# A change to a kernel

A Trainium2 kernel in Tile. Each change is traced through the code before it is run; then its result is given, and at the end why.

## The inputs

From the reference program:

~~~python
D_MODEL = 1024
BATCH = 1
SEQ = 512
DEPTH = 2
D_PLE = 256
D_LRU = 3 * D_MODEL // 4
D_RET = 3 * D_MODEL // 4
D_SGU = D_MODEL // 2
D_MIX = D_LRU + D_RET + D_SGU
LRU_BLOCKS = 8
LRU_BLOCK_DIM = D_LRU // LRU_BLOCKS
CONV_WIDTH = 4
LRU_C = 8.0
RET_HEADS = 6
RET_HEAD_DIM = D_RET // RET_HEADS
RET_CHUNK = 128
ROPE_BASE = 10000.0
SGU_GROUPS = 4
SGU_GROUP_DIM = D_SGU // SGU_GROUPS
SGU_CHUNK = 128
D_IN = 2 * D_LRU + 4 * D_RET + 3 * D_SGU
EPS = 1e-6
kernel_name = "hymba_lru_retention_sgu_trunk"
_first_inputs = setup_inputs
_narrow_inputs = setup_inputs
~~~

The reference program's inputs, by name, type and shape:

~~~text
x: float32 [1, 512, 1024]
p: float32 [2, 1, 512, 256]
positions: int32 [1, 512]
mix_norm: float32 [2, 1024]
w_in: float32 [2, 1024, 6144]
lru_conv_w: float32 [2, 4, 768]
lru_conv_b: float32 [2, 768]
lru_w_a: float32 [2, 8, 96, 96]
lru_b_a: float32 [2, 768]
lru_w_x: float32 [2, 8, 96, 96]
lru_b_x: float32 [2, 768]
lru_lambda: float32 [2, 768]
ret_norm: float32 [2, 768]
sgu_ln_g: float32 [2, 512]
sgu_ln_b: float32 [2, 512]
sgu_w_s: float32 [2, 4, 128, 128]
sgu_b_s: float32 [2, 4, 128]
w_out: float32 [2, 2048, 1024]
ple_norm: float32 [2, 1024]
w_ple_gate: float32 [2, 1024, 1024]
w_ple_proj: float32 [2, 256, 1024]
final_norm: float32 [1024]
~~~

## The kernel

This version passes the check below.

~~~python
from collections import deque
from contextlib import ExitStack
import numpy as np
import concourse.bass as bass
import concourse.tile as tile
from concourse import mybir
from concourse._compat import with_exitstack
F32 = mybir.dt.float32
F32R = mybir.dt.float32r
I32 = mybir.dt.int32
AF = mybir.ActivationFunctionType
ALU = mybir.AluOpType
P = 128
DM, S, DEPTH = 1024, 512, 2
KD = DM // P
NH, DH = 6, 128
D_LRU, D_RET, D_SGU = 768, 768, 512
RET_DECAY = 1.0 - 2.0 ** (-5.0 - np.arange(6))
CHUNK_DECAY = [float(x) for x in RET_DECAY**128]
OFF = {"xl": 0, "gl": 768, "q": 1536, "k": 2304, "v": 3072, "gr": 3840, "u": 4608, "vs": 5120, "gs": 5632}
EPS = 1e-6
LB, NB = 96, 8
LRU_GROUPS = [(0, 1), (2, 3), (4, 5), (6, 7)]
FAST = (("W11", "x11", "X"), ("W21", "x12", "Z"), ("Ta", "u1", "Y"), ("Tc", "v2", "X"), ("Tb", "v3", "X"), ("W22", "u4", "Y"), ("Td", "x22", "X"))
FIRST = ("W11", "W21", "Ta")
RSQRT_MAGIC = 1597463007.0
ROUND = 12582912.0
V_MIX, V_PLE, V_FIN, V_CW, V_CB, V_BA, V_BX, V_LAM, V_RN = 0, 16, 32, 40, 88, 100, 116, 132, 148
V_LG, V_LB, NVEC = 160, 168, 176
LOOK = 4
WARM = 11
def plan():
    out = []
    for l in range(DEPTH):
        out += [(l, "in", OFF["xl"] + P * f, 1024) for f in range(6)]
        out += [(l, "fast", (name, c), 1024) for name, _, _ in FAST for c in range(2)]
        lg = [(l, "lg", g, 2 * LB * len(LRU_GROUPS[g])) for g in range(4)]
        for c in range(4):
            if c % 2 == 1:
                out += [lg[c // 2]]
            out += [(l, "in", OFF["u"] + P * c, 1024), (l, "in", OFF["gs"] + P * c, 1024)]
        out += [(l, "osg", 0, 1024), (l, "osg", 1, 1024), lg[2], (l, "osg", 2, 1024), (l, "osg", 3, 1024), lg[3]]
        for h in range(NH):
            if h == 4:
                out += [(l, "inv", (OFF["v"] + P * h, kh), 1024) for kh in range(2)]
            out += [(l, "in", OFF[n] + P * h, 1024) for n in ("k", "q", "gr")]
        out += [(l, "in", OFF["gl"] + P * f, 1024) for f in range(6)]
        for f in range(0, 8, 2):
            out += [(l, "oret", f, 768), (l, "oret", f + 1, 768), (l, "olru", f, 768), (l, "olru", f + 1, 768)]
        out += [(l, "p", 0, 1024)]
        for f in range(8):
            out += [(l, "gate", P * f, 1024)]
            if f % 4 == 0:
                out += [(l, "pp", f // 4, 1024)]
    return out
def blocks_of(chunk):
    l, kind, idx, n = chunk
    if kind != "fast":
        return [chunk]
    return [(l, "quad", (q, idx[1]), n) for q in {"Ta": ("W12",), "Tc": ("W22",), "Tb": ("W12", "W22"), "Td": ("W21",)}.get(idx[0], idx[:1])]
def stored():
    return list(dict.fromkeys(b for chunk in plan() for b in blocks_of(chunk)))
def rows(chunk):
    return LB if chunk[1] == "lg" else P
SLOTS = [
    {"y": range(0, 16), "uy": range(16, 32), "v": range(36, 40), "vs": range(32, 36), "xc": range(16, 20), "sgu": range(22, 30), "v45": (30, 31),
     "ret": list(range(22, 30)) + list(range(32, 36)), "lru": list(range(36, 40)) + list(range(16, 22)) + [30, 31], "p": range(32, 36)},
    {"y": range(16, 32), "uy": range(0, 16), "v": range(36, 40), "vs": range(32, 36), "xc": range(0, 4), "sgu": range(6, 14), "v45": (14, 15),
     "ret": list(range(6, 14)) + list(range(32, 36)), "lru": list(range(36, 40)) + list(range(0, 6)) + [14, 15], "p": range(0, 4)},
    {"y": range(0, 0)},
]
@with_exitstack
def trunk(ctx, tc, a):
    nc = tc.nc
    cp = ctx.enter_context(tc.tile_pool(name="cp", bufs=1))
    wp = ctx.enter_context(tc.tile_pool(name="wp", bufs=4))
    tp = ctx.enter_context(tc.tile_pool(name="tp", bufs=2))
    ps = ctx.enter_context(tc.tile_pool(name="ps", bufs=4, space=bass.MemoryType.PSUM))
    V, SC, G, T = nc.vector, nc.scalar, nc.gpsimd, nc.tensor
    def f32(t):
        return t.bitcast(F32)
    def slot_tiles(slots, name):
        return [cp.tile([P, S], F32, tag=f"a{s}", name=f"{name}{i}") for i, s in enumerate(slots)]
    def act_tiles(slots, name):
        t = [cp.tile([P, S], F32R, tag=f"a{s}", name=f"{name}{i}") for i, s in enumerate(slots)]
        return list(zip(t[0::2], t[1::2]))
    chunks = plan()
    at, offs = 0, {}
    for b in stored():
        offs[b] = at
        at += rows(b) * b[3]
    st = {"raw": 0, "cv": 0, "use": 0}
    raws, ready, sums = {}, {}, {}
    def halves(i, n):
        return [slice(0, n // 2), slice(n // 2, n)] if i < 2 else [slice(0, n)]
    def source(b):
        return a["wall"][offs[b] : offs[b] + rows(b) * b[3]].rearrange("(p c) -> p c", p=rows(b))
    def after(i):
        l, kind, idx, n = chunks[i]
        before = {"Ta": "W11", "Tc": "Ta", "Td": "Tc"}.get(idx[0]) if kind == "fast" else None
        return chunks.index((l, kind, (before, idx[1]), n)) if before else -1
    def emit_raw():
        i = st["raw"]
        l, kind, idx, n = chunks[i]
        m = rows(chunks[i])
        running = kind == "fast" and idx[0] in ("W11", "Ta", "Tc", "Td")
        if after(i) >= 0:
            r = sums[idx[1]]
        elif running:
            r = sums[idx[1]] = wp.tile([P, 1024], F32, tag="rawq", name=f"rawq{i}", bufs=2)
        else:
            r = wp.tile([P, 1024], F32, tag="raw", name=f"raw{i}")
        for k, b in enumerate(blocks_of(chunks[i])):
            if k or after(i) >= 0:
                G.dma_start(out=r, in_=source(b), accum_op=ALU.add)
            else:
                for c in halves(i, n):
                    nc.sync.dma_start(out=r[:m, c], in_=source(b)[:, c])
        raws[i] = r
        st["raw"] += 1
    def emit_cv():
        i = st["cv"]
        l, kind, idx, n = chunks[i]
        r = raws.pop(i)
        if kind == "p":
            x = act_tiles(SLOTS[l]["p"], f"p{l}_")
            for k in range(2):
                SC.copy(x[k][0], r[:, S * k : S * k + S])
                V.tensor_sub(x[k][1], r[:, S * k : S * k + S], f32(x[k][0]))
            ready[i] = x
        else:
            hi = wp.tile([P, 1024], F32R, tag="whi", name=f"whi{i}")
            lo = wp.tile([P, 1024], F32R, tag="wlo", name=f"wlo{i}")
            m = rows(chunks[i])
            for c in halves(i, n):
                if i < 2:
                    V.tensor_copy(hi[:m, c], r[:m, c])
                else:
                    SC.copy(hi[:m, c], r[:m, c])
                if kind == "in" and idx < OFF["gl"] and i > 3:
                    SC.activation(lo[:m, c], r[:m, c], AF.Copy, scale=-1.0)
                    G.dma_start(out=lo[:m, c], in_=source(chunks[i])[:, c], accum_op=ALU.add)
                else:
                    V.tensor_sub(lo[:m, c], r[:m, c], f32(hi[:m, c]))
            ready[i] = (hi, lo)
        st["cv"] += 1
    def prefetch(upto):
        while st["cv"] < min(upto, len(chunks)):
            while st["raw"] < min(st["cv"] + 3, len(chunks)) and after(st["raw"]) < st["cv"]:
                emit_raw()
            emit_cv()
    def take(l, kind, idx):
        i = st["use"]
        assert chunks[i][:3] == (l, kind, idx), (chunks[i], l, kind, idx)
        prefetch(i + 1)
        st["use"] += 1
        return ready.pop(i)
    bg = deque()
    side = []
    def step(pe, evict=None, look=LOOK, n_bg=3, pre=None):
        prefetch(st["use"] + look)
        pe()
        for e in side:
            e[0] -= 1
        while side and side[0][0] <= 0:
            side.pop(0)[1]()
        for _ in range(min(n_bg, len(bg))):
            bg.popleft()()
        if pre:
            pre()
        if evict:
            evict()
    def drain():
        while bg:
            bg.popleft()()
    def mm3(out, wh, wl, xh, xl, first, last, more=False):
        T.matmul(out, wh, xh, start=first, stop=False, skip_group_check=more)
        T.matmul(out, wh, xl, start=False, stop=False, skip_group_check=more)
        T.matmul(out, wl, xh, start=False, stop=last, skip_group_check=more)
    def bank(tag="mm", bufs=4, shape=(P, S), name="acc"):
        return ps.tile(list(shape), F32, tag=tag, name=name, bufs=bufs)
    cst = cp.tile([P, 4], F32, name="cst")
    V.memset(cst[:, 0:1], float(np.float32(np.pi / 2)))
    V.memset(cst[:, 1:2], 1e-34)
    SC.activation(cst[:, 2:3], cst[:, 0:1], AF.Square)
    vec = cp.tile([P, NVEC], F32, name="vec")
    nc.scalar.dma_start(out=vec, in_=a["vecs"])
    hT = cp.tile([P, KD, S], F32, name="hT")
    for d in range(KD):
        nc.sync.dma_start(out=hT[:, d, :], in_=a["xT"][:, d, :])
        if d < 2:
            emit_raw()
    spt = tp.tile([P, S], F32, tag="r0", name="spt")
    lam, *sp_tmp = [spt[:, 2 * NB * i : 2 * NB * i + 2 * NB] for i in range(5)]
    nc.sync.dma_start(out=lam, in_=a["vecs"][:, V_LAM : V_LAM + 2 * NB])
    ident = cp.tile([P, P], F32, name="ident")
    nc.sync.dma_start(out=ident, in_=a["ident"])
    inv = cp.tile([P, 2], F32, name="inv")
    nc.sync.dma_start(out=inv, in_=a["rope_c"])
    retc = cp.tile([P, 3 * NH], F32, name="retc")
    nc.sync.dma_start(out=retc, in_=a["ret_c"])
    cosT = cp.tile([P, S], F32, name="cosT")
    sinT = cp.tile([P, S], F32, name="sinT")
    posi = cosT.bitcast(I32)
    nc.sync.dma_start(out=posi, in_=a["positions"].partition_broadcast(P))
    ones = cp.tile([P, P], F32, name="ones")
    V.memset(ones, 1.0)
    mask = cp.tile([P, P], F32, name="mask")
    G.affine_select(mask, ones, pattern=[[1, P]], compare_op=ALU.is_ge, fill=0.0, base=0, channel_multiplier=-1)
    onesr = cp.tile([P, P], F32R, name="onesr")
    V.tensor_copy(onesr, ones)
    warm = bank("o", 1, name="warm")
    for _ in range(WARM):
        T.matmul(warm[:, :P], ones, ones, start=True, stop=True)
    def ret_c(i, h):
        return retc[:, NH * i + h : NH * i + h + 1]
    def col(base, i):
        return vec[:, base + i : base + i + 1]
    def rsqrt(v, n):
        y = tp.tile([P, n], F32, tag="rs_y", name="rs_y", bufs=4)
        t = tp.tile([P, n], F32, tag="rs_t", name="rs_t", bufs=4)
        V.tensor_scalar(y.bitcast(I32), v.bitcast(I32), -0.5, RSQRT_MAGIC, op0=ALU.mult, op1=ALU.add)
        for _ in range(3):
            V.tensor_mul(t, y, y)
            V.scalar_tensor_tensor(t, t, -0.5, v, op0=ALU.mult, op1=ALU.mult)
            V.scalar_tensor_tensor(y, t, 1.5, y, op0=ALU.add, op1=ALU.mult)
        return y
    nrm = {}
    def norm_tile(d, wbase, x):
        h = hT[:, d, :]
        if x is not None:
            SC.activation(x[d][0], h, AF.Copy, scale=col(wbase, d))
            V.scalar_tensor_tensor(x[d][1], h, col(wbase, d), f32(x[d][0]), op0=ALU.mult, op1=ALU.subtract)
        norm_square(d, slice(0, S))
    def norm_square(d, c):
        n = c.stop - c.start
        sq = tp.tile([P, S], F32, tag="sq", name=f"sq{d}")
        SC.activation(sq[:, :n], hT[:, d, c], AF.Square)
        if d == 0:
            nrm["acc"] = tp.tile([P, S], F32, tag="m2", name="nacc")
            nrm["sq0"] = sq
        elif d == 1:
            V.tensor_add(nrm["acc"], nrm["sq0"], sq)
        else:
            if n < S and d == KD - 1:
                nrm["last"] = sq
            else:
                (V if d == KD - 1 else G).tensor_add(nrm["acc"][:, c], nrm["acc"][:, c], sq[:, :n])
    def norm_stat(t0=0, nt=4, diag=True):
        v = tp.tile([P, nt], F32, tag="nv", name="nv")
        if diag:
            pst = bank("st", 1, (P, 4), name="nst")
            for t in range(nt):
                T.matmul(pst[:, t : t + 1], nrm["acc"][:, P * (t0 + t) : P * (t0 + t) + P], ones[:, 0:1], start=True, stop=True)
            V.tensor_scalar(v, pst, 1.0 / DM, EPS, op0=ALU.mult, op1=ALU.add)
        else:
            pst = [bank(tag, 1, (P, 1), name="nst" + tag) for tag in ("st", "o")]
            for t in range(nt):
                T.matmul(pst[t], nrm["acc"][:, P * (t0 + t) : P * (t0 + t) + P], ones[:, 0:1], start=True, stop=False)
            for t in range(nt):
                T.matmul(pst[t], nrm["last"][:, P * t : P * t + P], ones[:, 0:1], start=False, stop=True)
            for t in range(nt):
                V.tensor_scalar(v[:, t : t + 1], pst[t], 1.0 / DM, EPS, op0=ALU.mult, op1=ALU.add)
        r = rsqrt(v, nt)
        if not diag:
            return r
        rh = tp.tile([P, 4], F32R, tag="rh", name="rh")
        rl = tp.tile([P, 4], F32R, tag="rl", name="rl")
        V.tensor_copy(rh, r)
        V.tensor_sub(rl, r, f32(rh))
        nrm["dg"] = [tp.tile([P, S], F32R, tag=t, name="n" + t, bufs=b) for t, b in (("sgm", 1), ("sq", 2))]
        for x, dg in zip((rh, rl), nrm["dg"]):
            for t in range(4):
                V.tensor_scalar(dg[:, P * t : P * t + P], ident, f32(x)[:, t : t + 1], None, op0=ALU.mult)
        nrm["r"] = r
    def norm_bcast():
        R = bank("st", 1, name="nR")
        T.matmul(R, onesr, nrm["dg"][0], start=True, stop=False)
        T.matmul(R, onesr, nrm["dg"][1], start=False, stop=True)
        nrm["R"] = tp.tile([P, S], F32, tag="R", name="R", bufs=1)
        SC.copy(nrm["R"], R)
        rn = tp.tile([P, 8], F32, tag="rn", name="rn")
        V.tensor_copy(rn[:, 0:4], nrm["r"])
        V.tensor_mul(rn[:, 4:8], nrm["r"], nrm["r"])
        nrm["rn"] = rn
    def feat_steps(l, y, kinds, evicts, look=LOOK, n_bg=3, mid=None):
        accs = []
        def pe():
            ws = [take(l, *k) for k in kinds]
            for _ in kinds:
                accs.append(bank())
            for k in range(KD):
                for acc, (wh, wl) in zip(accs, ws):
                    mm3(acc, wh[:, P * k : P * k + P], wl[:, P * k : P * k + P], *y[k], k == 0, k == KD - 1)
            if mid:
                mid()
        step(pe, lambda: [e(acc) for e, acc in zip(evicts, accs)], look=look, n_bg=n_bg)
    def tok_steps(l, y, off, evict):
        ws = []
        for th in range(2):
            accs = []
            def pe():
                if not ws:
                    ws.extend([take(l, "inv", (off, 0)), take(l, "inv", (off, 1))])
                acc = bank(shape=(P, 2, 256))
                accs.append(acc)
                for j in range(2):
                    t = slice(P * (2 * th + j), P * (2 * th + j) + P)
                    for k in range(KD):
                        wh, wl = ws[k // 4]
                        c = slice(256 * (k % 4), 256 * (k % 4) + 256)
                        mm3(acc[:, j, :], y[k][0][:, t], y[k][1][:, t], wh[:, c], wl[:, c], k == 0, k == KD - 1)
            step(pe, lambda: evict(th, accs[0]), look=LOOK if th == 0 else LOOK - 2)
    def split_to(x, src, e=None):
        SC.copy(x[0], src)
        (e or V).tensor_sub(x[1], src, f32(x[0]))
    def silu_scaled(acc, name):
        x = tp.tile([P, S], F32, tag="sg", name=f"sx{name}", bufs=3)
        V.tensor_mul(x, acc, nrm["R"])
        SC.activation(x, x, AF.Silu)
        return x
    def parts(x, bits, n):
        out = []
        for _ in range(n):
            if x == 0.0:
                break
            e = np.floor(np.log2(x))
            q = 2.0 ** (e - bits + 1)
            h = np.floor(x / q) * q
            out.append(float(h))
            x -= h
        return out
    def rope_tables():
        ang = tp.tile([P, S], F32, tag="m2", name="ang")
        n1 = tp.tile([P, S], F32, tag="r0", name="n1")
        n2 = tp.tile([P, S], F32, tag="r1", name="n2")
        big = 2 * np.pi * 2.0**14
        c1 = parts(big, 9, 5)
        c2 = parts(2 * np.pi, 9, 5)
        tmp = tp.tile([P, S], F32, tag="m2", name="angt")
        p2 = float(np.float32(2 * np.pi))
        def red(n, c, out=ang, x=ang):
            return lambda: V.scalar_tensor_tensor(out, n, -c, x, op0=ALU.mult, op1=ALU.add)
        def first():
            V.tensor_copy(ang, posi)
            V.tensor_scalar(ang, ang, inv[:, 0:1], None, op0=ALU.mult)
        def rnd(n, m, x=ang):
            def f():
                V.tensor_scalar(n, x, float(1.0 / m), ROUND, op0=ALU.mult, op1=ALU.add)
                V.tensor_scalar(n, n, -ROUND, None, op0=ALU.add)
            return f
        def last():
            V.tensor_scalar(ang, ang, float(np.float32(3.1415925)), -float(np.float32(3.1415925)), op0=ALU.min, op1=ALU.max)
            SC.activation(sinT, ang, AF.Sin, scale=inv[:, 1:2])
            SC.activation(n1, ang, AF.Abs)
            SC.activation(cosT, n1, AF.Sin, scale=-1.0, bias=cst[:, 0:1])
        ops = [first, rnd(n1, big), red(n1, c1[0]), red(n1, c1[1])]
        ops += [red(n1, c1[2], out=tmp), red(n1, c1[3], out=tmp, x=tmp), rnd(n2, 2 * np.pi, x=tmp), red(n2, c2[0])]
        ops += [red(n1, c1[2]), red(n2, c2[1]), red(n1, c1[3]), red(n2, c2[2]), red(n1, c1[4]), red(n2, c2[3]), red(n2, c2[4])]
        ops += [rnd(n1, 2 * np.pi), red(n1, p2), red(n1, 2 * np.pi - p2), last]
        return ops
    sp4 = cp.tile([P, 2 * NB], F32, name="sp4")
    spm8 = cp.tile([P, 2 * NB], F32, name="spm8")
    def softplus():
        e, d, s, q = sp_tmp
        V.tensor_scalar(d, lam, -1.0, None, op0=ALU.mult)
        V.tensor_tensor(e, lam, d, op=ALU.max)
        SC.activation(e, e, AF.Exp, scale=-1.0)
        V.tensor_scalar(s, e, 2.0, None, op0=ALU.add)
        V.reciprocal(s, s)
        V.tensor_mul(s, s, e)
        V.tensor_mul(q, s, s)
        V.tensor_scalar(e, q, 1.0 / 17, 1.0 / 15, op0=ALU.mult, op1=ALU.add)
        for k in (13, 11, 9, 7, 5, 3, 1):
            V.tensor_mul(e, e, q)
            V.tensor_scalar(e, e, 1.0 / k, None, op0=ALU.add)
        V.tensor_mul(e, e, s)
        V.tensor_scalar(d, d, 0.0, None, op0=ALU.max)
        V.scalar_tensor_tensor(d, e, 2.0, d, op0=ALU.mult, op1=ALU.add)
        V.tensor_scalar(sp4, d, 4.0, None, op0=ALU.mult)
        V.tensor_scalar(spm8, d, -8.0, None, op0=ALU.mult)
    y = act_tiles(SLOTS[0]["y"], "y0_")
    norm_tile(0, V_MIX, y)
    prefetch(1)
    for d in range(1, KD):
        norm_tile(d, V_MIX, y)
    def norm_finish():
        norm_stat()
        norm_bcast()
    for l in range(DEPTH):
        U = cp.tile([LB, NB, S], F32, tag="U", name="U")
        xc = {}
        def lru_split(g):
            def f():
                for b, x in zip(LRU_GROUPS[g], act_tiles(SLOTS[l]["xc"], f"xc{l}{g}_")):
                    SC.copy(x[0][:LB], U[:, b, :])
                    V.tensor_sub(x[1][:LB], U[:, b, :], f32(x[0])[:LB])
                    xc[b] = x
            return f
        uy = act_tiles(SLOTS[l]["uy"], f"uy{l}_")
        def fast_sums(j):
            z = [tp.tile([P, S], F32, tag="sq", name=f"fz{j}{i}") for i in range(2)]
            e = [tp.tile([P, 2, 256], F32, tag="m2", name=f"fe{j}{i}") for i in range(2)]
            def sums():
                for i in range(2):
                    SC.activation(z[i], hT[:, 2 * j + i, :], AF.Copy, scale=col(V_MIX + 8 * l, 2 * j + i))
                n1, n2 = slice(0, 256), slice(256, 512)
                V.tensor_sub(e[0][:, 0, :], z[0][:, n2], z[1][:, n2])
                V.tensor_sub(e[0][:, 1, :], e[0][:, 0, :], z[0][:, n1])
                V.tensor_sub(e[1][:, 0, :], z[0][:, n1], z[0][:, n2])
                V.tensor_add(e[1][:, 1, :], z[1][:, n1], e[0][:, 1, :])
            def split():
                for i in range(2):
                    split_to(uy[2 * j + i], e[i].rearrange("p a b -> p (a b)"))
            return [sums, split]
        def fast_operand(name, k, t):
            if name[0] == "x":
                x, c = y[2 * k + int(name[2]) - 1], 256 * (int(name[1]) - 1)
            else:
                i = ("u1", "v2", "v3", "u4").index(name)
                x, c = uy[2 * k + i // 2], 256 * (i % 2)
            c = slice(c + P * t, c + P * t + P)
            return x[0][:, c], x[1][:, c]
        def blocks(c):
            at = P * c
            while at < P * c + P:
                b, r = divmod(at, LB)
                n = min(LB - r, P * c + P - at)
                yield b, r, at - P * c, n
                at += n
        def conv(c):
            def f(acc):
                u = tp.tile([P, S], F32, tag="r1", name=f"xcv{c}")
                xs = tp.tile([P, S], F32, tag="sg", name=f"xs{c}", bufs=3)
                V.tensor_mul(xs, acc, nrm["R"])
                SC.activation(u, xs, AF.Identity, scale=col(V_CW, l * 24 + 18 + c), bias=col(V_CB, l * 6 + c))
                for j in range(1, 4):
                    V.scalar_tensor_tensor(u[:, j:], xs[:, : S - j], col(V_CW, l * 24 + 6 * (3 - j) + c), u[:, j:], op0=ALU.mult, op1=ALU.add)
                for b, r, r0, n in blocks(c):
                    nc.scalar.dma_start(out=U[r : r + n, b, :], in_=u[r0 : r0 + n, :])
            return f
        feat_steps(l, y, [("in", 0), ("in", P)], [conv(0), conv(1)], mid=norm_finish)
        bg.extend([f for j in range(4) for f in fast_sums(j)])
        for c in range(2, 6):
            feat_steps(l, y, [("in", P * c)], [conv(c)])
            if l == 0 and c == 2:
                softplus()
        rn = nrm["rn"]
        bs = cp.tile([P, 512], F32, tag="qk", name="bs")
        ws = cp.tile([P, 4, P], F32, tag="qq", name="ws")
        bt = cp.tile([P, 512], F32, tag="qt", name="bt")
        nc.sync.dma_start(out=bs, in_=a["sgu_b_s"][l].partition_broadcast(P))
        nc.sync.dma_start(out=ws, in_=a["wsT"][l])
        G.affine_select(ws, ws, pattern=[[0, 4], [1, P]], compare_op=ALU.is_ge, fill=0.0, base=0, channel_multiplier=-1)
        vs = slot_tiles(SLOTS[l]["vs"], f"vs{l}_")
        v4 = slot_tiles(SLOTS[l]["v"], f"v{l}_")
        bst = tp.tile([P, 4, 2, 6], F32, tag="bst", name="bst", bufs=1)
        mv = tp.tile([P, 4, 2], F32, tag="mv", name="mv", bufs=1)
        def ln_stats(t):
            for c in range(2):
                V.bn_stats(bst[:, t, c, :], vs[t][:, 256 * c : 256 * c + 256])
        banks = {}
        def fast_step(name, xn, at):
            first = name in FIRST
            def pe():
                ws = [take(l, "fast", (name, c)) for c in range(2)]
                if first:
                    banks[at] = [bank() for _ in range(2)]
                for t in range(2):
                    for k in range(4):
                        wh, wl = ws[k // 2]
                        c = slice(512 * (k % 2), 512 * (k % 2) + 512)
                        xh, xl = fast_operand(xn, k, t)
                        mm3(banks[at][t], xh, xl, wh[:, c], wl[:, c], first and k == 0, k == 3, more=not first)
            def ev():
                for t in range(2):
                    acc = banks[at][t]
                    if name == "W11":
                        SC.copy(v4[t], acc)
                    elif name == "W21":
                        V.tensor_add(v4[t], acc, v4[t])
                    elif name == "Tc":
                        SC.copy(vs[t], acc)
                    elif name == "Tb":
                        SC.copy(vs[2 + t], acc)
                        V.tensor_sub(vs[2 + t], banks["Y"][t], vs[2 + t])
                        ln_stats(2 + t)
                    elif name == "W22":
                        V.tensor_sub(vs[t], acc, vs[t])
                        ln_stats(t)
                    elif name == "Td":
                        SC.copy(v4[2 + t], acc)
            step(pe, ev, n_bg=3)
        def ln_apply():
            for t in range(4):
                V.bn_aggr(mv[:, t, :], bst[:, t, :, :])
            vv = tp.tile([P, 4], F32, tag="nv", name="lnv")
            V.tensor_mul(vv, mv[:, :, 1], rn[:, 4:8])
            V.tensor_scalar(vv, vv, EPS, None, op0=ALU.add)
            r = rsqrt(vv, 4)
            V.tensor_mul(r, r, rn[:, 0:4])
            for t in range(4):
                V.tensor_scalar(vs[t], vs[t], mv[:, t, 0:1], r[:, t : t + 1], op0=ALU.subtract, op1=ALU.mult)
        def bias_rows():
            rs = bank("o", 1, name="rs")
            T.matmul(rs, ones, ws.rearrange("p a b -> p (a b)"), start=True, stop=True)
            for c in range(4):
                g = slice(P * c, P * c + P)
                V.scalar_tensor_tensor(bt[:, g], rs[:, g], col(V_LB, 4 * l + c), bs[:, g], op0=ALU.mult, op1=ALU.add)
        def lru_group(g):
            rts, Ts, sTs, wsg = {}, {}, {}, []
            grp = LRU_GROUPS[g]
            def gate_step(gate, b):
                accs = []
                def pe():
                    if not wsg:
                        wsg.extend(take(l, "lg", g))
                    acc = (bank("sc", 2) if gate else bank())[:LB]
                    accs.append(acc)
                    c = LB * (gate * len(grp) + b - grp[0])
                    mm3(acc, wsg[0][:LB, c : c + LB], wsg[1][:LB, c : c + LB], xc[b][0][:LB], xc[b][1][:LB], True, True)
                def ev():
                    t = tp.tile([P, S], F32, tag=f"r{gate}", name=f"rg{gate}{b}")[:LB]
                    SC.activation(t, accs[0], AF.Sigmoid, bias=col(V_BA if gate == 0 else V_BX, l * NB + b)[:LB])
                    if gate == 0:
                        rts[b] = t
                    else:
                        V.tensor_mul(U[:, b, :], U[:, b, :], t)
                step(pe, ev, look=LOOK if (gate == 0 and b == grp[0]) else LOOK - 1, n_bg=1)
            for b in grp:
                for gate in range(2):
                    gate_step(gate, b)
            def tanh_exp():
                for b in grp:
                    Ts[b] = tp.tile([P, S], F32, tag="r1", name=f"lT{b}")[:LB]
                    SC.activation(Ts[b], rts[b], AF.Tanh, scale=sp4[:LB, l * NB + b : l * NB + b + 1])
                for b in grp:
                    SC.activation(rts[b], rts[b], AF.Exp, scale=spm8[:LB, l * NB + b : l * NB + b + 1])
            def sqrts():
                for b in grp:
                    sTs[b] = tp.tile([P, S], F32, tag="sq", name=f"sT{b}")[:LB]
                    SC.activation(sTs[b], Ts[b], AF.Sqrt, bias=cst[:LB, 1:2])
            def recur(b):
                def f():
                    u, A = U[:, b, :], rts[b]
                    V.scalar_tensor_tensor(A, A, 1.0, Ts[b], op0=ALU.add, op1=ALU.mult)
                    V.tensor_scalar(A, A, -1.0, 1.0, op0=ALU.mult, op1=ALU.add)
                    V.scalar_tensor_tensor(Ts[b], A, 1.0, sTs[b], op0=ALU.add, op1=ALU.mult)
                    V.tensor_mul(u, u, Ts[b])
                    V.tensor_tensor_scan(u, A, u, 0.0, op0=ALU.mult, op1=ALU.add)
                return f
            bg.extend([tanh_exp, sqrts] + [recur(b) for b in grp])
        drain()
        if l == 0:
            bg.extend(rope_tables())
        for product in FAST[:-1]:
            fast_step(*product)
        bg.extend([ln_apply, bias_rows])
        fast_step(*FAST[-1])
        drain()
        sm = act_tiles(SLOTS[l]["sgu"], f"sm{l}_")
        for c in range(4):
            hold = {}
            def mix():
                mx = bank("o", 1, (P, 4, P), name="mx")
                for n in range(4):
                    T.matmul(mx[:, n, :], vs[n][:, P * c : P * c + P], ws[:, c, :], start=True, stop=True)
                m1 = tp.tile([P, 4, P], F32, tag="m2", name=f"m1_{c}")
                b = bt[:, P * c : P * c + P].unsqueeze(1).to_broadcast([P, 4, P])
                V.scalar_tensor_tensor(m1, mx, col(V_LG, 4 * l + c), b, op0=ALU.mult, op1=ALU.add)
                m1 = m1.rearrange("p a b -> p (a b)")
                V.tensor_mul(m1, m1, nrm["R"])
                hold["m1"] = m1
            def u_ev(acc):
                hold["m2"] = tp.tile([P, S], F32, tag="m2", name=f"m2_{c}")
                V.tensor_mul(hold["m2"], hold["m1"], acc)
            def g_ev(acc):
                sg = silu_scaled(acc, f"s{c}")
                m2 = hold["m2"]
                def fin(c=c):
                    V.tensor_mul(m2, m2, sg)
                    split_to(sm[c], m2)
                bg.append(fin)
            if c % 2 == 1:
                drain()
                lru_group(c // 2)
            feat_steps(l, y, [("in", OFF["u"] + P * c)], [u_ev], mid=mix)
            if c % 2 == 0:
                bg.append(lru_split(c // 2))
            feat_steps(l, y, [("in", OFF["gs"] + P * c)], [g_ev])
        def sgu_out():
            for f in range(4):
                accs = []
                if f == 1:
                    bg.append(lru_split(2))
                elif f == 2:
                    drain()
                    lru_group(2)
                elif f == 3:
                    bg.append(lru_split(3))
                def pe():
                    wh, wl = take(l, "osg", f)
                    for j in range(2):
                        acc = bank()
                        accs.append(acc)
                        for k in range(4):
                            c = slice(256 * k + P * j, 256 * k + P * j + P)
                            mm3(acc, wh[:, c], wl[:, c], *sm[k], k == 0, k == 3)
                def ev():
                    for j in range(2):
                        d = 2 * f + j
                        V.tensor_add(hT[:, d, :], hT[:, d, :], accs[j])
                step(pe, ev)
        drain()
        sgu_out()
        drain()
        lru_group(3)
        rm = act_tiles(SLOTS[l]["ret"], f"rm{l}_")
        def values(h, n):
            if h < 4:
                return v4[n][:, P * h : P * h + P]
            return v45[n // 2].rearrange("p (a b) -> p a b", a=2)[:, n % 2, P * (h % 2) : P * (h % 2) + P]
        for h in range(NH):
            if h == 4:
                v45 = slot_tiles(SLOTS[l]["v45"], f"v45{l}_")
                tok_steps(l, y, OFF["v"] + P * h, lambda th, acc: SC.copy(v45[th].rearrange("p (a b) -> p a b", a=2), acc))
            hd = {}
            def rope_ev(nm):
                def f(acc):
                    t = cp.tile([P, S], F32, tag="qt", name=f"rt{nm}{h}")
                    o = cp.tile([P, S], F32, tag="q" + nm, name=f"{nm}{h}")
                    V.tensor_mul(t[0:64, :], acc[64:128, :], sinT[64:128, :])
                    V.tensor_mul(t[64:128, :], acc[0:64, :], sinT[0:64, :])
                    V.tensor_mul(o, acc, cosT)
                    V.tensor_add(o, o, t)
                    hd[nm] = o
                return f
            def g_ev(acc):
                hd["sg"] = silu_scaled(acc, f"r{h}")
            feat_steps(l, y, [("in", OFF["k"] + P * h)], [rope_ev("k")])
            feat_steps(l, y, [("in", OFF["q"] + P * h)], [rope_ev("q")])
            def scores(h=h, hd=hd):
                k, q = hd["k"], hd["q"]
                kf = tp.tile([P, 8], F32, tag="kf", name=f"kf{h}")
                V.tensor_scalar(kf[:, 0:4], rn[:, 4:8], ret_c(0, h), None, op0=ALU.mult)
                V.tensor_scalar(kf[:, 4:8], rn[:, 4:8], ret_c(1, h), None, op0=ALU.mult)
                b = bank("sc", 2, (P, 4, P), name="sc")
                t = bank("sc", 2, (P, 4, P), name="kt")
                s = tp.tile([P, 4, P], F32, tag="r1", name=f"s{h}")
                kn = tp.tile([P, 4, P], F32, tag="r0", name=f"kn{h}")
                for n in range(3):
                    T.transpose(t[:, n, :], k[:, P * n : P * n + P], ident)
                for n in range(4):
                    c = slice(P * n, P * n + P)
                    T.matmul(b[:, n, :], k[:, c], q[:, c], start=True, stop=True)
                for n in range(3):
                    SC.activation(kn[:, n, :], t[:, n, :], AF.Copy, scale=kf[:, 4 + n : 5 + n])
                for n in range(4):
                    V.scalar_tensor_tensor(s[:, n, :], b[:, n, :], kf[:, n : n + 1], mask, op0=ALU.mult, op1=ALU.mult)
                hd["s"], hd["kn"] = s, kn
            def states(h=h, hd=hd):
                kv = bank("st", 1, (P, 4, P), name="kv")
                st_ = tp.tile([P, 4, P], F32, tag="r1", name=f"st{h}")
                for n in range(3):
                    T.matmul(kv[:, n, :], hd["kn"][:, n, :], values(h, n), start=True, stop=True)
                for n in range(3):
                    if n == 0:
                        V.tensor_copy(st_[:, 0, :], kv[:, 0, :])
                    else:
                        V.scalar_tensor_tensor(st_[:, n, :], st_[:, n - 1, :], CHUNK_DECAY[h], kv[:, n, :], op0=ALU.mult, op1=ALU.add)
                hd["st"] = st_
            def omm(h=h, hd=hd):
                o = bank("o", 1, name="o")
                for n in range(4):
                    c = slice(P * n, P * n + P)
                    T.matmul(o[:, c], hd["s"][:, n, :], values(h, n), start=True, stop=n == 0)
                    if n:
                        T.matmul(o[:, c], hd["q"][:, c], hd["st"][:, n - 1, :], start=False, stop=True)
                of = tp.tile([P, 8], F32, tag="of", name=f"of{h}")
                V.tensor_scalar(of[:, 0:4], rn[:, 0:4], ret_c(2, h), None, op0=ALU.mult)
                V.tensor_mul(of[:, 4:8], of[:, 0:4], of[:, 0:4])
                oq = cp.tile([P, 4, P], F32, tag="qt", name="oq")
                SC.activation(oq.rearrange("p a b -> p (a b)"), o, AF.Square)
                v = tp.tile([P, 4], F32, tag="nv", name="ov")
                V.reduce_sum(v, oq, axis=mybir.AxisListType.X)
                V.scalar_tensor_tensor(v, v, 1.0 / DH, of[:, 4:8], op0=ALU.mult, op1=ALU.mult)
                V.tensor_scalar(v, v, EPS, None, op0=ALU.add)
                r = rsqrt(v, 4)
                V.tensor_mul(r, r, of[:, 0:4])
                ob = tp.tile([P, S], F32, tag="sq", name="ob")
                for t in range(4):
                    SC.activation(ob[:, P * t : P * t + P], o[:, P * t : P * t + P], AF.Copy, scale=r[:, t : t + 1])
                hd["ob"] = ob
            def otr(h=h, hd=hd):
                oT = bank("o", 1, name="oT")
                for t in range(4):
                    c = slice(P * t, P * t + P)
                    T.transpose(oT[:, c], hd["ob"][:, c], ident)
                m = tp.tile([P, S], F32, tag="m2", name=f"rm{h}")
                V.scalar_tensor_tensor(m, oT, col(V_RN, l * 6 + h), hd["sg"], op0=ALU.mult, op1=ALU.mult)
                split_to(rm[h], m)
            feat_steps(l, y, [("in", OFF["gr"] + P * h)], [g_ev])
            side.extend([[1, scores], [2, states], [3, omm], [5, otr]])
            side.sort(key=lambda e: e[0])
        ml = act_tiles(SLOTS[l]["lru"], f"ml{l}_")
        for c in range(6):
            hc = tp.tile([P, S], F32, tag="r0", name=f"hc{c}")
            for b, r, r0, n in blocks(c):
                nc.scalar.dma_start(out=hc[r0 : r0 + n, :], in_=U[r : r + n, b, :])
            def gl_ev(acc):
                sg = silu_scaled(acc, f"l{c}")
                V.tensor_mul(hc, hc, sg)
                split_to(ml[c], hc)
            feat_steps(l, y, [("in", OFF["gl"] + P * c)], [gl_ev])
        z = act_tiles(SLOTS[l]["y"], f"z{l}_")
        for f in range(0, 8, 2):
            accs = {}
            for kind, x, first in (("oret", rm, True), ("olru", ml, False)):
                for j in range(2):
                    def pe():
                        wh, wl = take(l, kind, f + j)
                        if first:
                            accs[j] = bank()
                        for k in range(6):
                            c = slice(P * k, P * k + P)
                            mm3(accs[j], wh[:, c], wl[:, c], *x[k], first and k == 0, not first and k == 5)
                    def ev():
                        if not first:
                            d = f + j
                            V.tensor_add(hT[:, d, :], hT[:, d, :], accs[j])
                            norm_tile(d, V_PLE + 8 * l, z)
                    step(pe, ev)
        last = l == DEPTH - 1
        y = None if last else act_tiles(SLOTS[l + 1]["y"], f"y{l + 1}_")
        x = take(l, "p", 0)
        wpp = None
        tails = [(f, slice(0, S)) for f in range(KD)]
        if last:
            tails = tails[:6] + [(f, slice(256 * c, 256 * c + 256)) for c in range(2) for f in (6, 7)]
        wg, fins = {}, []
        for f, tk in tails:
            n = tk.stop - tk.start
            accs = []
            def pe(f=f, tk=tk, n=n, accs=accs):
                nonlocal wpp
                if f not in wg:
                    wg[f] = take(l, "gate", P * f)
                if f % 4 == 0:
                    wpp = take(l, "pp", f // 4)
                acc, b = bank(), bank("sc", 2, name=f"pp{f}")
                accs.extend([acc[:, :n], b[:, :n]])
                wh, wl = wg[f]
                for k in range(KD):
                    c = slice(P * k, P * k + P)
                    mm3(acc[:, :n], wh[:, c], wl[:, c], z[k][0][:, tk], z[k][1][:, tk], k == 0, k == KD - 1)
                for k in range(2):
                    c = slice(S * k + P * (f % 4), S * k + P * (f % 4) + P)
                    mm3(b[:, :n], wpp[0][:, c], wpp[1][:, c], x[k][0][:, tk], x[k][1][:, tk], k == 0, k == 1)
                if f == 1:
                    norm_finish()
            def ev(f=f, tk=tk, n=n, accs=accs):
                g = tp.tile([P, S], F32, tag="sg", name=f"pg_{f}", bufs=3)[:, :n]
                h = hT[:, f, tk]
                V.tensor_mul(g, accs[0], nrm["R"][:, tk])
                SC.activation(g, g, AF.Sigmoid)
                V.tensor_mul(g, g, accs[1])
                V.tensor_add(h, h, g)
                if last:
                    norm_square(f, tk)
                    SC.activation(h, h, AF.Copy, scale=col(V_FIN, f))
                else:
                    norm_tile(f, V_MIX + 8 * (l + 1), y)
            if f == 0:
                first_ev = ev
            step(pe, None if f == 0 else ev, pre=first_ev if f == 1 else None)
            if last and f == KD - 1:
                fins.append((tk.start // P, norm_stat(tk.start // P, 2, False)))
    for t0, r in fins:
        for t in range(2):
            tok = slice(P * (t0 + t), P * (t0 + t) + P)
            for half in range(2):
                acc = bank()
                for d in range(4):
                    T.transpose(acc[:, P * d : P * d + P], hT[:, 4 * half + d, tok], ident)
                o = cp.tile([P, S], F32, tag=f"a{32 + 2 * (t0 + t) + half}", name=f"o{t0}{t}{half}")
                if half == 0 or t0 == 0:
                    SC.activation(o, acc, AF.Copy, scale=r[:, t : t + 1])
                else:
                    V.tensor_scalar(o, acc, r[:, t : t + 1], None, op0=ALU.mult)
                nc.sync.dma_start(out=a["out"][tok, S * half : S * half + S], in_=o)
def layout(inp):
    f = np.float32
    w_in, w_out = inp["w_in"], inp["w_out"]
    p = np.ascontiguousarray(inp["p"][:, 0].transpose(0, 2, 1)).reshape(DEPTH, 2, P, S)
    def kt(w, r0, n, f0, nf):
        return w[r0 : r0 + n * P, f0 : f0 + nf].reshape(n, P, nf).transpose(1, 0, 2)
    arrs = []
    for l, kind, idx, n in stored():
        if kind == "quad":
            k, f0 = int(idx[0][1]) - 1, OFF[("v", "vs")[int(idx[0][2]) - 1]]
            x = np.stack([w_in[l][P * j : P * j + P, f0 : f0 + 512] for j in (4 * idx[1] + k, 4 * idx[1] + 2 + k)], 1)
        elif kind == "p":
            x = p[l].transpose(1, 0, 2)
        elif kind == "pp":
            x = kt(inp["w_ple_proj"][l], 0, 2, 512 * idx, 512)
        elif kind == "in":
            x = kt(w_in[l], 0, 8, idx, P)
        elif kind == "inv":
            x = kt(w_in[l], 512 * idx[1], 4, idx[0], 256)
        elif kind == "lg":
            b = LRU_GROUPS[idx]
            x = np.concatenate([inp[w][l, b[0] : b[-1] + 1].transpose(1, 0, 2).reshape(LB, -1) for w in ("lru_w_a", "lru_w_x")], 1)
        elif kind == "osg":
            x = kt(w_out[l], 1536, 4, 256 * idx, 256)
        elif kind == "oret":
            x = kt(w_out[l], 768, 6, P * idx, P)
        elif kind == "olru":
            x = kt(w_out[l], 0, 6, P * idx, P)
        else:
            x = kt(inp["w_ple_gate"][l], 0, 8, idx, P)
        assert x.size == rows((l, kind)) * n
        arrs.append(x.reshape(-1))
    def cols(v):
        return v.reshape(-1, P).T
    def cols96(v):
        return np.concatenate([v.reshape(-1, LB).T, np.zeros((P - LB, v.size // LB), f)])
    vecs = np.concatenate([(cols96 if k in ("lru_b_a", "lru_b_x", "lru_lambda") else cols)(inp[k]) for k in ("mix_norm", "ple_norm", "final_norm", "lru_conv_w", "lru_conv_b", "lru_b_a", "lru_b_x", "lru_lambda", "ret_norm", "sgu_ln_g", "sgu_ln_b")], 1)
    assert vecs.shape == (P, NVEC)
    half = DH // 2
    invf = (10000.0 ** (-np.arange(half) / half)).astype(f)
    sgn = np.concatenate([np.ones(half, f), -np.ones(half, f)])
    g, at = RET_DECAY[None, :], np.arange(P)[:, None]
    ret_c = np.concatenate([g ** -(at + 1.0) * DH**-0.5, g ** (P - 1.0 - at) * DH**-0.5, g ** (at + 1.0)], 1)
    return {
        "wall": np.concatenate(arrs),
        "xT": np.ascontiguousarray(inp["x"][0].T.reshape(KD, P, S).transpose(1, 0, 2)),
        "vecs": np.ascontiguousarray(vecs),
        "positions": np.ascontiguousarray(inp["positions"][0]),
        "rope_c": np.stack([np.concatenate([invf, invf]), sgn], 1),
        "ident": np.eye(P, dtype=f),
        "ret_c": ret_c.astype(f),
        "sgu_b_s": np.ascontiguousarray(inp["sgu_b_s"].reshape(DEPTH, 512)),
        "wsT": np.ascontiguousarray(inp["sgu_w_s"].transpose(0, 3, 1, 2)),
    }
def kernel(**inputs):
    import concourse.bacc as _bacc
    from concourse.bass_utils import run_bass_kernel_spmd as _run
    nc = _bacc.Bacc("TRN2", target_bir_lowering=False, num_devices=1)
    arrays = layout({k: np.asarray(v) for k, v in inputs.items()})
    aps = {n: nc.dram_tensor(f"in_{n}", x.shape, mybir.dt.from_np(x.dtype), kind="ExternalInput").ap() for n, x in arrays.items()}
    aps["out"] = nc.dram_tensor("out_dram", (S, DM), F32, kind="ExternalOutput").ap()
    with tile.TileContext(nc) as tc:
        trunk(tc, aps)
    r = _run(nc, [{f"in_{n}": x for n, x in arrays.items()}], core_ids=[0])
    return r.results[0]["out_dram"].reshape(1, S, DM)
~~~

## The check

Each version is built for the chip and then run in the instruction-level simulator with its race detector on. The run must end, and the outputs must be finite and agree with the reference within bounds. A version can fail by a data race, a semaphore race, a deadlock, NaN or inf, wrong values, a read of memory that it has not written, or a refusal by the build. The simulator fills memory that was never written with NaN and refuses most reads of bytes that still belong to an earlier tile. Tile gives a tile its slot at its first write; tiles of one tag take their slots in the order in which the code first writes them, while other ready work may be reordered; a deadlock over slots is found when the kernel is built.

## Change 1, to the kernel above

~~~diff
--- before.py
+++ after.py
@@ -21,7 +21,7 @@
 EPS = 1e-6
 LB, NB = 96, 8
 LRU_GROUPS = [(0, 1), (2, 3), (4, 5), (6, 7)]
-FAST = (("W11", "x11", "X"), ("W21", "x12", "Z"), ("Ta", "u1", "Y"), ("Tc", "v2", "X"), ("Tb", "v3", "X"), ("W22", "u4", "Y"), ("Td", "x22", "X"))
+FAST = (("W11", "x11", "X"), ("W21", "x12", "Z"), ("Ta", "u1", "Y"), ("Tc", "v2", "X"), ("Tb", "v3", "X"), ("Td", "x22", "X"), ("W22", "u4", "Y"))
 FIRST = ("W11", "W21", "Ta")
 RSQRT_MAGIC = 1597463007.0
 ROUND = 12582912.0
@@ -156,8 +156,9 @@
         st["use"] += 1
         return ready.pop(i)
     bg = deque()
+    lazy = deque()
     side = []
-    def step(pe, evict=None, look=LOOK, n_bg=3, pre=None):
+    def step(pe, evict=None, look=LOOK, n_bg=3, pre=None, n_lazy=1):
         prefetch(st["use"] + look)
         pe()
         for e in side:
@@ -166,6 +167,8 @@
             side.pop(0)[1]()
         for _ in range(min(n_bg, len(bg))):
             bg.popleft()()
+        for _ in range(min(n_lazy, len(lazy))):
+            lazy.popleft()()
         if pre:
             pre()
         if evict:
@@ -283,7 +286,7 @@
         V.tensor_copy(rn[:, 0:4], nrm["r"])
         V.tensor_mul(rn[:, 4:8], nrm["r"], nrm["r"])
         nrm["rn"] = rn
-    def feat_steps(l, y, kinds, evicts, look=LOOK, n_bg=3, mid=None):
+    def feat_steps(l, y, kinds, evicts, look=LOOK, n_bg=3, mid=None, n_lazy=1):
         accs = []
         def pe():
             ws = [take(l, *k) for k in kinds]
@@ -294,7 +297,7 @@
                     mm3(acc, wh[:, P * k : P * k + P], wl[:, P * k : P * k + P], *y[k], k == 0, k == KD - 1)
             if mid:
                 mid()
-        step(pe, lambda: [e(acc) for e, acc in zip(evicts, accs)], look=look, n_bg=n_bg)
+        step(pe, lambda: [e(acc) for e, acc in zip(evicts, accs)], look=look, n_bg=n_bg, n_lazy=n_lazy)
     def tok_steps(l, y, off, evict):
         ws = []
         for th in range(2):
@@ -428,21 +431,24 @@
                 n = min(LB - r, P * c + P - at)
                 yield b, r, at - P * c, n
                 at += n
+        xs_at = slot_tiles([*SLOTS[l]["vs"], *SLOTS[l]["v"][2:]], f"xs{l}_")
         def conv(c):
-            def f(acc):
+            xs = xs_at[c]
+            def taps():
                 u = tp.tile([P, S], F32, tag="r1", name=f"xcv{c}")
-                xs = tp.tile([P, S], F32, tag="sg", name=f"xs{c}", bufs=3)
-                V.tensor_mul(xs, acc, nrm["R"])
                 SC.activation(u, xs, AF.Identity, scale=col(V_CW, l * 24 + 18 + c), bias=col(V_CB, l * 6 + c))
                 for j in range(1, 4):
                     V.scalar_tensor_tensor(u[:, j:], xs[:, : S - j], col(V_CW, l * 24 + 6 * (3 - j) + c), u[:, j:], op0=ALU.mult, op1=ALU.add)
                 for b, r, r0, n in blocks(c):
                     nc.scalar.dma_start(out=U[r : r + n, b, :], in_=u[r0 : r0 + n, :])
+            def f(acc):
+                V.tensor_mul(xs, acc, nrm["R"])
+                lazy.append(taps)
             return f
         feat_steps(l, y, [("in", 0), ("in", P)], [conv(0), conv(1)], mid=norm_finish)
         bg.extend([f for j in range(4) for f in fast_sums(j)])
         for c in range(2, 6):
-            feat_steps(l, y, [("in", P * c)], [conv(c)])
+            feat_steps(l, y, [("in", P * c)], [conv(c)], n_lazy=0)
             if l == 0 and c == 2:
                 softplus()
         rn = nrm["rn"]
@@ -465,7 +471,7 @@
             def pe():
                 ws = [take(l, "fast", (name, c)) for c in range(2)]
                 if first:
-                    banks[at] = [bank() for _ in range(2)]
+                    banks[at] = [bank("sc", 2) if at == "Z" else bank() for _ in range(2)]
                 for t in range(2):
                     for k in range(4):
                         wh, wl = ws[k // 2]
@@ -490,7 +496,7 @@
                         ln_stats(t)
                     elif name == "Td":
                         SC.copy(v4[2 + t], acc)
-            step(pe, ev, n_bg=3)
+            step(pe, ev)
         def ln_apply():
             for t in range(4):
                 V.bn_aggr(mv[:, t, :], bst[:, t, :, :])
@@ -551,13 +557,13 @@
                 return f
             bg.extend([tanh_exp, sqrts] + [recur(b) for b in grp])
         drain()
-        if l == 0:
-            bg.extend(rope_tables())
         for product in FAST[:-1]:
             fast_step(*product)
         bg.extend([ln_apply, bias_rows])
         fast_step(*FAST[-1])
         drain()
+        if l == 0:
+            lazy.extend(rope_tables())
         sm = act_tiles(SLOTS[l]["sgu"], f"sm{l}_")
         for c in range(4):
             hold = {}
@@ -615,6 +621,8 @@
         sgu_out()
         drain()
         lru_group(3)
+        while lazy:
+            lazy.popleft()()
         rm = act_tiles(SLOTS[l]["ret"], f"rm{l}_")
         def values(h, n):
             if h < 4:
~~~

### Trace

1. The hunks, in order.
- `FAST` swaps its last two products: `Td` (bank X) is now sixth and `W22` (bank Y) last.
- `lazy` is a new deque. `step` pops `n_lazy=1` entry after the `bg` pops and before `pre` and `evict`. `feat_steps` passes `n_lazy` on.
- `conv` now writes `xs` to tiles on tags a32..a35, a38 and a39 (not tag `sg`). Its taps are queued in `lazy`. The steps for c=2..5 use `n_lazy=0`.
- Bank Z moves from PSUM tag `mm` to `sc`.
- `fast_step` calls `step(pe, ev)`, so `n_bg` stays 3 and `n_lazy` is 1.
- `rope_tables()` is queued in `lazy` after the fast products, one op per step (tags m2, r0, r1). It was in `bg` before them.
- `lazy` is emptied after `lru_group(3)`.

2. Does the `FAST` order break the running weight sums? The chain is Ta after W11, Tc after Ta, Td after Tc. The swap keeps these in order, and W22 takes its own `raw` tile. `emit_raw` runs only if `after(st["raw"]) < st["cv"]`. When raw equals cv this holds, since a predecessor has a smaller index. `plan()` and the consuming loop read the same `FAST`, so `take`'s assert holds.

3. Are the products still right? X accumulates W11, Tc, Tb, Td. Tb's eviction reads Y while it holds Ta only, and W22 adds to Y later. Td copies X to `v4[2+t]`. W22 is then meant to form `vs[t] = Y - vs[t]` from the value that Tc saved. Apart from where `ln_apply` falls, the values agree.

4. Who writes `bst` before `ln_apply`? `ln_stats(2 + t)` runs in Tb's eviction, and `ln_stats(t)` in W22's. The code does `bg.extend([ln_apply, bias_rows])` and then `fast_step(*FAST[-1])`, which is now W22. `step` runs `pe()`, pops up to three from `bg`, and only then calls `evict()`. The `drain()` ahead of the products emptied `bg`, so both new entries are popped in this step. `ln_apply` is therefore traced before W22's eviction, and `V.bn_aggr(mv[:, t, :], bst[:, t, :, :])` for t=0 and 1 reads `bst[:, 0:2]`, which layer 0 has not written at that point. It also normalises `vs[0]` and `vs[1]` while they still hold Tc's saved sum. This is a certain fault at run time. Whether something stops the kernel before the run remains to be seen.

5. Are the taps finished before their `xs` slots are reused? The first `feat_steps` pops `lazy` while it is empty, then its evictions queue taps 0 and 1. Steps c=2..5 queue four more and pop none, so six wait. Products 1..7 pop one each:
- W11 taps 0, W21 taps 1, Ta taps 2.
- Tc runs taps 3, then writes `vs[0..1]` (a32, a33), whose `xs` were read by taps 0 and 1.
- Tb runs taps 4, then writes `vs[2..3]` (a34, a35), read by taps 2 and 3.
- Td runs taps 5, then writes `v4[2..3]` (a38, a39), read by taps 4 and 5.
- W11's eviction writes `v4[0..1]` (a36, a37), which are not `xs` slots.

`xs = xs_at[c]` is bound in each `conv(c)` call, so no closure drifts. U is complete before `lru_split(0)`.

6. In layer 1, a32..a35 last held layer 0's `p` tiles, read in the gate loop, and a38 and a39 held `ml` tiles, read in the `olru` steps. Both sets of reads are traced before `conv`'s evictions in layer 1, so those slots can be released.

7. PSUM count: mm 4, sc 2, st 1 and o 1 make 8 banks. Z takes both `sc` banks in W21 and is read in that step's eviction. The next `sc` users are the gate steps, so these slots come free.

8. Can the rope temporaries, now spread out, share their tags? `tp` has `bufs=2`, and `ang` and `tmp` both carry tag `m2`. Before the change, three ops per step ran through the fast products, which write no `m2` tile. Now the first trip after `lazy.extend` is c=0:
- `pe` ends with `mix`, which first writes `m1_0`: m2 slot one.
- One `lazy` op runs, `first`: `V.tensor_copy(ang, posi)`, m2 slot two.
- `evict` is `u_ev`: `V.tensor_mul(hold["m2"], hold["m1"], acc)`, the first write of `m2_0`, which needs a third slot.

9. Can either slot be released before `m2_0` is written? `m1_0` is an input of that same multiply, so its release follows it. `ang` is still used by later ops, up to `last`. Could the scheduler run those ops early, as other ready work? Ops 2..4 can run with `n1`. Op 5, `red(n1, c1[2], out=tmp)`, is the first write of `tmp`, also tag `m2`. In the code it comes four steps after `m2_0`, and first writes of one tag keep code order. `rnd(n2, 2 * np.pi, x=tmp)` needs `tmp`, `red(n2, c2[0])` needs `n2`, and `last` needs every reduction of `ang`. Hence `ang`'s release waits on `tmp`, `tmp` waits behind `m2_0`, and `m2_0` waits on `ang` or on `m1_0`, which it reads itself. The cycle is closed.

10. Could older `m2` tiles offer another slot? `nacc` and the `fe` tiles are finished and use the same two slots. Even with both free, the three live tiles `m1_0`, `ang` and `m2_0` exceed two. No schedule avoids this.

11. The last pops: about 19 rope ops at one per step would also overlap `r0` and `r1` use by the tiles in `lru_group(0)`. That only adds pressure. The `while lazy` flush comes long after the block in step 9.

12. Weighing. Two faults are certain. The unwritten `bst` read of step 4 would surface when the kernel runs, as NaN or an unwritten read. The `m2` slot cycle of step 9 comes later in the program, but a slot deadlock is found while the kernel is built, before any instruction is simulated, so it is met first. The forecast is a deadlock at build over the two `m2` slots.

Verdict before the run: it deadlocks (chance of passing: 2 in 100).

### Result

The version deadlocked.

~~~text
DeadlockException: Deadlock detected!
Tile kf2_2132 (needed by I-2133, InstTensorScalarPtr from kernel.py::653) is waiting for a slot of tag 'kf' of pool 'tp' (bufs=2); all of that tag's slots are held by kf0_1779, kf1_1951.
Tile of2_2252 (needed by I-2253, InstTensorScalarPtr from kernel.py::688) is waiting for a slot of tag 'of' of pool 'tp' (bufs=2); all of that tag's slots are held by of0_1890, of1_2071.
Tile m2_0_955 (needed by I-956, InstTensorTensor from kernel.py::582) is waiting for a slot of tag 'm2' of pool 'tp' (bufs=2); all of that tag's slots are held by ang_896, m1_0_950.
Tile mx_1169 (needed by I-1170, InstMatmult from kernel.py::573) is waiting for a slot of tag 'o' of pool 'ps' (bufs=1); all of that tag's slots are held by mx_1071.
Tile xc03_0_1566 (needed by I-1570, InstTensorCopy from kernel.py::399) is waiting for a slot of tag 'a16' of pool 'cp' (bufs=1); all of that tag's slots are held by xc02_0_1433.
Tile acc_1271 (needed by I-1272, InstMatmult from kernel.py::180) is waiting for a slot of tag 'mm' of pool 'ps' (bufs=4); all of that tag's slots are held by acc_1046, acc_1144, acc_1250, acc_920.
Tile rg03_1255 (needed by I-1256, InstActivation from kernel.py::530) is waiting for a slot of tag 'r0' of pool 'tp' (bufs=2); all of that tag's slots are held by n1_897, rg02_1240.
Tile whi32_1324 (needed by I-1326, InstTensorCopy from kernel.py::139) is waiting for a slot of tag 'whi' of pool 'wp' (bufs=4); all of that tag's slots are held by whi28_1140, whi29_1185, whi30_1231, whi31_1267.
Tile xc03_2_1568 (needed by I-1572, InstTensorCopy from kernel.py::399) is waiting for a slot of tag 'a18' of pool 'cp' (bufs=1); all of that tag's slots are held by xc02_2_1435.
Tile raw36_1401 (needed by I-1402, InstDMACopy from kernel.py::118) is waiting for a slot of tag 'raw' of pool 'wp' (bufs=4); all of that tag's slots are held by raw32_1229, raw33_1265, raw34_1322, raw35_1366.
[cut]
~~~

## Trying a fix

Step 9 found the slot cycle: `m2_0_955` waits on tag `m2`, held by `ang_896` and `m1_0_950`; `n1_897` also blocks `r0`. The four rope temporaries need idle storage: a20, a21, a30, a31. Step 4's early `ln_apply` must follow W22's eviction.

~~~diff
--- before.py
+++ after.py
@@ -335,11 +335,8 @@
         return out
     def rope_tables():
-        ang = tp.tile([P, S], F32, tag="m2", name="ang")
-        n1 = tp.tile([P, S], F32, tag="r0", name="n1")
-        n2 = tp.tile([P, S], F32, tag="r1", name="n2")
+        ang, n1, n2, tmp = slot_tiles([20, 21, 30, 31], "rope")
         big = 2 * np.pi * 2.0**14
         c1 = parts(big, 9, 5)
         c2 = parts(2 * np.pi, 9, 5)
-        tmp = tp.tile([P, S], F32, tag="m2", name="angt")
         p2 = float(np.float32(2 * np.pi))
         def red(n, c, out=ang, x=ang):
@@ -560,7 +557,8 @@
         for product in FAST[:-1]:
             fast_step(*product)
-        bg.extend([ln_apply, bias_rows])
+        bg.append(bias_rows)
         fast_step(*FAST[-1])
         drain()
+        ln_apply()
         if l == 0:
             lazy.extend(rope_tables())
~~~

The rope tiles leave `m2`, `r0` and `r1`. Their new slots held layer 0's `uy`, last read by the fast products, and are next written by `v45` and `ml`, after the `lazy` flush, so no cycle forms and no space is added. `ln_apply` now follows both `ln_stats` pairs and precedes `mix`. The remaining risk is another slot or ordering fault in the deferred taps that the deadlock hid; the counts in steps 5 to 7 make that unlikely. Chance of passing: 90 in 100.

The patched version passed the check.

The run confirms that the patched version passes, though it was not run on a chip. The patch cures both faults and keeps the new `FAST` order and the spread rope ops. It gives up queuing `ln_apply` beside the last product; swapping `Td` back to last would allow that, at the cost of that part of the change. Neither hunk was tested alone, so the run does not prove each necessary.

## Why change 1 failed

The deciding rule, given with the check, is that tiles of one tag are first written in the order in which the code writes them, so the fifth rope op's write of `tmp` cannot pass the tile that waits. In the passing kernel the rope ops ran from `bg`: six products at three pops took 18 of the 19, and the seventh took the last, before the first `mix`.

The second rule is that `step` pops `bg` before it calls `evict`. There the sixth product was `W22`, so both `ln_stats` pairs came before `ln_apply`.

The trace in hindsight. Steps 8 and 9 decided it, and the message confirms both holders of `m2`. Step 5 has one false count: "Products 1..7 pop one each". Six taps wait, so products 1 to 6 pop one each and W22 pops none, since `min(n_lazy, len(lazy))` is 0. Its slot conclusions stand.

Step 4's second fault, `ln_apply` popped before W22's eviction, is real in the code, but the failing version never ran, since the build stopped first. The patched version mends it as well, so no run shows it by itself. The first result settles that the slot fault is met first. It does not isolate step 11's pressure on `r0`, although a rope tile does appear there as a holder.

To carry over. When a multi-op background sequence is spread over later steps, list the tags of its long-lived tiles and count them against the tiles of the same tag first written between its first and last op. A temporary that it first writes midway closes a cycle when an intervening tile of that tag can get a slot only from a tile that the sequence cannot release before it has written that temporary.
